# A change to a kernel

A Trainium2 kernel in raw Bass. Each change is traced through the code before it is run; then its result is given, and at the end why.

## The inputs

From the reference program:

~~~python
D_MODEL = 1024
BATCH = 1
SEQ = 256
DEPTH = 2
ROPE_THETA = 10000.0
NORM_EPS = 1e-6
NEG_INF = -1e30
FORCED_SCORE = 1e4
MLSTM_HEADS = 4
MLSTM_DH = D_MODEL // 8
MLSTM_W = MLSTM_HEADS * MLSTM_DH
MLSTM_CHUNK = 64
MLSTM_CONV = 4
MLSTM_GATE_CAP = 15.0
MOBA_HEADS = 4
MOBA_DH = D_MODEL // 8
MOBA_W = MOBA_HEADS * MOBA_DH
MOBA_BLOCK = 256
MOBA_TOPK = 3
MOBA_QCHUNK = 16
EVEN_SPLITS = (2 * MLSTM_W, 3 * MLSTM_W, 4 * MLSTM_W, 4 * MLSTM_W + 2 * MLSTM_HEADS,
               4 * MLSTM_W + 2 * MLSTM_HEADS + MOBA_W, 4 * MLSTM_W + 2 * MLSTM_HEADS + 2 * MOBA_W)
EVEN_IN = 4 * MLSTM_W + 2 * MLSTM_HEADS + 3 * MOBA_W
NSA_HEADS = 8
NSA_GROUPS = 2
NSA_REP = NSA_HEADS // NSA_GROUPS
NSA_DH = D_MODEL // 8
NSA_W = NSA_HEADS * NSA_DH
NSA_KV_W = NSA_GROUPS * NSA_DH
CMP_LEN = 32
CMP_STRIDE = 16
CMP_HIDDEN = 256
SEL_BLOCK = 64
SEL_TOPN = 8
WINDOW = 512
NSA_QCHUNK = 32
ODD_IN = NSA_W + 6 * NSA_KV_W + 3 * NSA_HEADS
MOE_GROUPS = 4
MOE_EXPERTS_PER_GROUP = 4
~~~

The reference program's inputs, by name, type and shape:

~~~text
x: float32 [1, 256, 1024]
mix_norm_0: float32 [1024]
w_in_0: float32 [1024, 3592]
mlstm_conv_0: float32 [4, 1024]
mlstm_gate_b_0: float32 [8]
mlstm_head_norm_0: float32 [512]
w_out_0: float32 [1024, 1024]
ffn_norm_0: float32 [1024]
router_group_0: float32 [1024, 4]
router_group_b_0: float32 [4]
router_expert_0: float32 [1024, 16]
router_expert_b_0: float32 [16]
moe_w1_0: float32 [16, 1024, 256]
moe_w3_0: float32 [16, 1024, 256]
moe_w2_0: float32 [16, 256, 1024]
mix_norm_1: float32 [1024]
w_in_1: float32 [1024, 2584]
nsa_cmp_pos_1: float32 [2, 32, 128]
nsa_cmp_k1_1: float32 [4096, 256]
nsa_cmp_k2_1: float32 [256, 128]
nsa_cmp_v1_1: float32 [4096, 256]
nsa_cmp_v2_1: float32 [256, 128]
w_out_1: float32 [1024, 1024]
ffn_norm_1: float32 [1024]
router_group_1: float32 [1024, 4]
router_group_b_1: float32 [4]
router_expert_1: float32 [1024, 16]
router_expert_b_1: float32 [16]
moe_w1_1: float32 [16, 1024, 256]
moe_w3_1: float32 [16, 1024, 256]
moe_w2_1: float32 [16, 256, 1024]
final_norm: float32 [1024]
~~~

## The kernel

This version passes the check below. Parts that the changes do not touch are left out, as marked.

~~~python
import concourse.bass as bass
from concourse import mybir
from contextlib import ExitStack
P = 128
T = 256
TT = T // P
D = 1024
KD = D // P
DH = 128
SCALE = float(DH) ** -0.5
EPS = 1e-6
NEG = -1e30
MH = 4
GATE_CAP = 15.0
CONV = 4
NG, REP, NH = 2, 4, 8
CMP_LEN, CMP_STRIDE, CMP_HID = 32, 16, 256
NCMP = (T - CMP_LEN) // CMP_STRIDE + 1
QUARTER = P // 4
GROUPS, PER_GROUP = 4, 4
EXPERTS = GROUPS * PER_GROUP
HID = D // 4
CAP = 64
LOGITS = GROUPS + EXPERTS
NSLOT = 12
SLOT = 2048
PAIRS = EXPERTS // 2
PAIR_LOADS = 6
S2 = 2 * CAP
BANK = 512
ARENA = 16640
# ... lines 32 to 38 stand in the diff
    _at += _n
NCONST = _at
N_FIRST = CONST_COLS["ones"][0]
class Jobs:
    def __init__(self, filled, emptied):
        self.filled_sem, self.emptied_sem = filled, emptied
        self.n_filled, self.n_emptied = [0] * 8, [0] * 8
        self.last = [None] * 8
        self.at = {}
        self.next = 0
    def plan(self, name, emptied=None, bank=None):
# ... lines 50 to 53 left out
        if emptied is None:
            self.n_emptied[bank] += 1
            emptied = (self.emptied_sem[bank], self.n_emptied[bank])
        self.at[name] = dict(bank=bank, filled=(self.filled_sem[bank], self.n_filled[bank]), emptied=emptied,
                             before=self.last[bank])
        self.last[bank] = emptied
def hybrid_kernel(nc, A, out):
# ... lines 61 to 65 left out
    AX = mybir.AxisListType.X
    ds = bass.ds
    ctx = ExitStack()
    with ctx:
# ... lines 70 to 90 left out
        arena = sb("arena", [P, ARENA])
        def C(name, rows=P):
            a, n = CONST_COLS[name]
            return const[0:rows, a:a + n]
        ident = C("ident")
# ... lines 96 to 117 left out
        rope_raw = view(8 * T, (8, T))
# ... lines 119 to 126 left out
        acols = view(16, (4, MH))
# ... lines 128 to 140 left out
        posm = view(TT * EXPERTS, (TT, EXPERTS))
# ... lines 142 to 156 left out
        q_raw = view(NH * T, (NH, T))
        kk_raw = view(4 * T, (4, T))
# ... lines 159 to 166 left out
        vcmp = view(NG * DH, parts=NCMP)
# ... lines 168 to 184 left out
        vec_step, act_step, pool_step = sem("vec_step"), sem("act_step"), sem("pool_step")
# ... lines 186 to 199 left out
        gates_ready, pads_zeroed, gelu_done, pc_exp_in, pc_exp_out, pc_ready = (
            sem("gates_ready"), sem("pads_zeroed"), sem("gelu_done"), sem("pc_exp_in"), sem("pc_exp_out"),
# ... lines 202 to 222 left out
        W0 = MH * DH
        Z0 = ([("qk", i, 256 * i) for i in range(4)]
              + [("vm", i, 2 * W0 + 256 * i) for i in range(2)]
              + [("rope", i, 4 * W0 + 2 * MH + 256 * i) for i in range(4)]
              + [("om", i, 3 * W0 + 256 * i) for i in range(2)]
              + [("vb", i, 6 * W0 + 2 * MH + 256 * i) for i in range(2)])
        QW, KW = NH * DH, NG * DH
        Z1 = ([("cmp", 0, QW), ("cmp", 1, QW + KW)]
              + [("rope", i, 256 * i) for i in range(4)]
              + [("rope", 4, QW + 2 * KW), ("rope", 5, QW + 4 * KW)]
              + [("vsw", 0, QW + 3 * KW), ("vsw", 1, QW + 5 * KW)])
        N_Z0, N_Z1, N_MOE = len(Z0), len(Z1), 3 * EXPERTS
# ... lines 235 to 244 left out
            return n % NSLOT
        def loads_before(n):
            return n // NSLOT
        jobs = Jobs(bank_filled, bank_emptied)
        def plan_norm(n):
            for j in range(4):
                jobs.plan(("x", n, j))
        def plan_out(layer):
            for i in range(4):
# ... lines 254 to 267 stand in the diff
            elif kind == "mN":
                jobs.plan((kind, *i), emptied=(lstm_sq, i[0] + 1))
            else:
                jobs.plan((kind, *i) if i else kind)
        plan_out(0)
        def plan_moe(layer):
            n = 1 + 2 * layer
            for j in range(4):
                jobs.plan(("x", n, j), bank=j)
            jobs.plan(("part", layer), bank=2)
            jobs.plan(("logits", layer), bank=3)
            jobs.plan(("pos", layer), bank=2)
            jobs.next = 0
# ... lines 281 to 293 stand in the diff
            else:
                jobs.plan((kind, *i) if i else kind)
        for i in range(4):
            jobs.plan(("cT", i))
        for hd in range(NH + 1):
            if hd + 1 < NH:
                jobs.plan(("aS", 1, 2 * hd + 2))
                jobs.plan(("aS", 1, 2 * hd + 3))
            if hd < NH:
                jobs.plan(("aT", 1, 2 * hd))
                jobs.plan(("aT", 1, 2 * hd + 1))
            if hd >= 1:
                jobs.plan(("aO", 1, hd - 1))
# ... lines 307 to 311 left out
        def open_bank(pe, name):
            if jobs.at[name]["before"] is not None:
                pe.wait_ge(*jobs.at[name]["before"])
            return bank(name)
        def fill(ins, name):
            ins.then_inc(jobs.at[name]["filled"][0], 1)
        def wait_filled(eng, name):
            eng.wait_ge(*jobs.at[name]["filled"])
            return bank(name)
        def emptied(ins, name):
            ins.then_inc(jobs.at[name]["emptied"][0], 1)
        def wait_emptied(eng, name):
            eng.wait_ge(*jobs.at[name]["emptied"])
        def mm(o, lhsT, rhs, first=True, last=True):
            return nc.tensor.matmul(o, lhsT, rhs, start=first, stop=last)
        def flip(o, i):
            n = i.shape[0]
            return nc.tensor.transpose(o, i, ident[0:n, 0:n])
# ... lines 330 to 349 left out
        def _(sp):
# ... lines 351 to 357 left out
            def load(n, dst, src):
                sp.dma_start(dst, src).then_inc(slot_loaded[slot_of(n)], 16)
            def wait_used(n):
# ... lines 361 to 375 left out
                elif name == "cmp":
                    if i % 4 < 3:
                        sp.wait_ge(cmp_used, 3 * (i // 4) + i % 4 + 1)
                    else:
                        sp.wait_ge(*jobs.at[("cmp1", i // 4)]["filled"])
# ... lines 381 to 397 left out
            def pair_loads(layer, n, pair):
                for c in range(PAIR_LOADS):
# ... lines 400 to 402 left out
                    dst = ring[:, slot_of(n + c):slot_of(n + c) + 1, :]
                    if k == KD:
                        src = w.rearrange("e (p k) n -> p e (k n)", k=k)[:, ds(e, 1), :]
                    else:
                        src = w.rearrange("e (k p) n -> p e k n", k=k)[:, ds(e, 1), :, :]
                        dst = dst.rearrange("p e (k n) -> p e k n", k=k)
                    yield c, dst, src
            def load_moe(layer):
# ... lines 411 to 423 left out
                with sp.If(nx > 0):
                    sp.wait_ge(y_filled, PAIRS * (layer + 1))
                    with sp.Fori(0, nx) as r:
                        with sp.Fori(0, PAIRS) as pair:
                            sp.wait_ge(more_pe[layer], (r * PAIRS + pair) * MORE_STEPS + 1)
                            for c, dst, src in pair_loads(layer, n0, pair):
                                sp.dma_start(dst, src).then_inc(more_loaded[layer], 16)
# ... lines 431 to 445 left out
            for i in range(N_Z0):
# ... lines 447 to 451 left out
                if i == N_Z0 - 3:
                    for dst, src in small + small2:
                        sp.dma_start(dst, src).then_inc(small_loaded, 16)
# ... lines 455 to 477 left out
        def _(pool):
            steps = [0]
            def step(ins):
                steps[0] += 1
                ins.then_inc(pool_step, 1)
                pool.wait_ge(pool_step, steps[0])
            nc.gpsimd.memset(v_ext[:, :, :, DH:DH + 1], 1.0).then_inc(ones_set, 1)
# ... lines 485 to 494 left out
                nc.gpsimd.tensor_tensor(rstd[:, n, :], rstd[:, n, :], C("power")[:, 0:TT], ALU.pow)\
                    .then_inc(rstd_ready, 1)
            def rope(layer, i, raw, cosd):
# ... lines 498 to 507 left out
            nc.gpsimd.tensor_scalar(gate_bias[:, :], gate_bias[:, :], 1.0 / GATE_CAP, 1.0, ALU.mult,
                                    ALU.mult).then_inc(bias_scaled, 1)
# ... lines 510 to 514 left out
            nc.gpsimd.tensor_tensor(small0[:, 4, :], small0[:, 3, :], C("power"), ALU.pow).then_inc(lstm_rstd, 1)
# ... lines 516 to 518 left out
            for i in range(2):
                wait_emptied(pool, ("z", 0, [k for k, z in enumerate(Z0) if z[0] == "om"][i]))
                o = og[:, :, 256 * i:256 * i + 256]
                g = head_gain[:, 256 * i:256 * i + 256].unsqueeze(1).to_broadcast([P, TT, 256])
                nc.gpsimd.tensor_tensor(o, o, g, ALU.mult).then_inc(og_ready, 1)
# ... lines 524 to 554 left out
            for kv in range(2):
                nc.gpsimd.memset(blocks[kv][:, :, NG * NCMP:QUARTER], 0.0).then_inc(pads_zeroed, 1)
            for i in range(6):
                raw = q_raw[:, 2 * i:2 * i + 2, :] if i < 4 else kk_raw[:, 2 * i - 8:2 * i - 6, :]
# ... lines 559 to 566 left out
        def _(act):
            steps = [0]
            def step(ins):
                steps[0] += 1
                ins.then_inc(act_step, 1)
                act.wait_ge(act_step, steps[0])
# ... lines 573 to 622 left out
            b = wait_filled(act, "gate0")
# ... lines 624 to 628 left out
            wait_emptied(act, "gate0")
# ... lines 630 to 664 left out
            def lstm_num(hd):
                b = wait_filled(act, ("mN", hd))
# ... lines 667 to 755 left out
            def copy_raw(i):
                dst = q_raw[:, 2 * i:2 * i + 2, :] if i < 4 else kk_raw[:, 2 * i - 8:2 * i - 6, :]
# ... lines 758 to 763 left out
            for kv in range(2):
                b = wait_filled(act, ("fold", kv))
                nc.scalar.activation(gelu_t[kv].rearrange("p a b -> p (a b)"), b[:, 0:2 * NG * NCMP],
                                     ACT.Gelu_apprx_tanh).then_inc(gelu_done, 1)
# ... lines 768 to 772 left out
            copy_out(gate_part, ("gp", 1), lambda b: b[:, 0:T])
# ... lines 774 to 776 left out
            b = wait_filled(act, "gate1")
            emptied(nc.scalar.activation(gates.rearrange("p t h c -> p (t h c)"), b[:, 0:TT * 3 * NH], ACT.Sigmoid),
                    "gate1")
# ... lines 780 to 783 left out
            for i in range(4):
                copy_out(pcT[i], ("cT", i), lambda b: b[0:NCMP, :])
            for hd in range(NH + 1):
# ... lines 787 to 789 left out
                if hd < NH:
                    copy_out(probsT1[2 * hd % 4], ("aT", 1, 2 * hd), lambda b: b[:, 0:384])
                if hd >= 1:
                    copy_out(yT[:, hd - 1, :], ("aO", 1, hd - 1), lambda b: b[:, 0:T])
# ... lines 794 to 796 left out
        def _(vec):
            steps = [0]
            def step(ins):
                steps[0] += 1
                ins.then_inc(vec_step, 1)
                vec.wait_ge(vec_step, steps[0])
            V = nc.vector
            def norm(n):
                vec.wait_ge(rstd_ready, n + 1)
                V.tensor_scalar(hs[:, 1, :], h[:, 1, :], rstd[:, n, 1:2], None, ALU.mult).then_inc(hsV_ready, 1)
                for j in (0, 2):
                    b = wait_filled(vec, ("x", n, j))
                    if n == 0 and j == 0:
                        vec.wait_ge(params_loaded, 16 * N_PARAMS)
                    if n == 1 and j == 0:
                        vec.wait_ge(small_loaded, 16 * N_SMALL)
                    for k in (2 * j, 2 * j + 1):
# ... lines 814 to 826 stand in the diff
                else:
                    dst = q_rot[:, 2 * i:2 * i + 2, :] if i < 4 else kk_rot[:, 2 * i - 8:2 * i - 6, :]
                V.tensor_tensor(dst.rearrange("p a b -> p (a b)"), sn, rope_cos[i % 2], ALU.add).then_inc(rope_ready, 1)
            def scores(layer, u):
                k, r = useq(layer, u), u % NPROB
                b = wait_filled(vec, ("aS", layer, u))
                if u >= NPROB:
                    vec.wait_ge(*jobs.at[("aT", layer, u - NPROB)]["filled"])
                for t, (a, z) in enumerate(((0, 128), (128, 384))):
                    ins = V.tensor_tensor_reduce(out=probs[r][:, a:z], in0=b[:, a:z], in1=C("mask_ts")[:, a:z],
                                                 scale=1.0, scalar=-3e38, op0=ALU.add, op1=ALU.max,
                                                 accum_out=amax[:, r, t:t + 1])
                emptied(ins, ("aS", layer, u))
                wait_emptied(vec, ("aS", layer, u))
                V.tensor_scalar(abias[:, r, :], amax[:, r, :], -SCALE, None, ALU.mult).then_inc(abias_ready, 1)
# ... lines 842 to 847 left out
            emptied(V.tensor_copy(cols[:, :], b[:, 0:96]), "cols")
            wait_emptied(vec, "cols")
            for i in range(4):
                if i == 2:
# ... lines 852 to 854 left out
                    step(V.tensor_tensor_scan(neg_f, one_row, rows0[1][:, T:2 * T], 0.0, ALU.mult, ALU.add))
                    step(V.scalar_tensor_tensor(out=a_row, in0=rows0[0][:, 0:T], scalar=GATE_CAP, in1=neg_f,
                                                op0=ALU.mult, op1=ALU.add))
# ... lines 858 to 860 left out
                if i == 3:
                    b = wait_filled(vec, "acols")
                    emptied(V.tensor_copy(acols.rearrange("p a b -> p (a b)"), b[:, 0:16]), "acols")
                    wait_emptied(vec, "acols")
                vec.wait_ge(conv_seeded, i + 1)
                b = bank(("z", 0, i))
                for j in range(CONV - 2, -1, -1):
                    s = CONV - 1 - j
                    for k in (2 * i, 2 * i + 1):
                        a = (k - 2 * i) * T
                        ins = V.scalar_tensor_tensor(out=qkT[:, k, s:T], in0=b[:, a:a + T - s],
                                                     scalar=cols[:, j * 8 + k:j * 8 + k + 1], in1=qkT[:, k, s:T],
                                                     op0=ALU.mult, op1=ALU.add)
                        if j:
                            ins.then_inc(vec_step, 1)
                            steps[0] += 1
                    if j:
                        vec.wait_ge(vec_step, steps[0])
                emptied(ins, ("z", 0, i))
            def lstm_arg(hd):
                b = wait_filled(vec, ("mB", hd // 2))
                a = (hd % 2) * T
                V.scalar_tensor_tensor(out=arg[hd % 2][:, 0:T], in0=C("mask_sT"), scalar=acols[:, 0, hd:hd + 1],
                                       in1=b[:, a:a + T], op0=ALU.add, op1=ALU.subtract)
                V.scalar_tensor_tensor(out=arg[hd % 2][:, T:384], in0=C("mask_sT")[:, 0:P],
                                       scalar=acols[:, 1, hd:hd + 1], in1=b[:, a + P:a + T],
                                       op0=ALU.add, op1=ALU.subtract).then_inc(arg_ready, 1)
            def lstm_weights(hd):
                b = wait_filled(vec, ("mS", hd))
                vec.wait_ge(decay_ready, hd + 1)
                if hd >= 2:
                    vec.wait_ge(*jobs.at[("mN", hd - 2)]["filled"])
                emptied(V.scalar_tensor_tensor(out=lstm_pT[hd % 2], in0=b[:, 0:384], scalar=SCALE, in1=arg[hd % 2],
                                               op0=ALU.mult, op1=ALU.mult), ("mS", hd))
            for hd in (0, 2):
                lstm_arg(hd)
                lstm_arg(hd + 1)
                lstm_weights(hd)
                lstm_weights(hd + 1)
            vec.wait_ge(lstm_sq, MH)
            den = num[:, :, :, DH]
            th = [small0[:, i, :].rearrange("p (t h) -> p t h", t=TT) for i in range(8)]
            step(V.scalar_tensor_tensor(out=th[1], in0=den, scalar=-1.0, in1=den, op0=ALU.mult, op1=ALU.max))
            step(V.tensor_tensor(th[1], th[1], acols[:, 2:4, :], ALU.max))
            step(V.reciprocal(small0[:, 2, :], small0[:, 1, :]))
# ... lines 906 to 912 stand in the diff
                sums(0, u)
                sums(0, u + 1)
            vec.wait_ge(lstm_rstd, 1)
            step(V.tensor_tensor(small0[:, 5, :], small0[:, 4, :], small0[:, 2, :], ALU.mult))
            vec.wait_ge(og_ready, 2)
            for hd in range(MH):
                for t in range(TT):
                    o = og[:, t, hd * DH:(hd + 1) * DH]
                    ins = V.scalar_tensor_tensor(out=o, in0=num[:, t, hd, 0:DH],
                                                 scalar=small0[:, 5, t * MH + hd:t * MH + hd + 1], in1=o,
                                                 op0=ALU.mult, op1=ALU.mult)
                if hd % 2:
                    ins.then_inc(lstm_y, 1)
            b = wait_filled(vec, ("yt", 0))
            emptied(V.tensor_copy(yT[:, 0:2, :].rearrange("p a b -> p (a b)"), b), ("yt", 0))
            def add_out(layer):
                for i in range(4):
                    b = wait_filled(vec, ("o", layer, i))
                    piece = h[:, i // 2, (i % 2) * BANK:(i % 2 + 1) * BANK]
                    V.tensor_tensor(piece, b, piece, ALU.add).then_inc(h_updated, 1)
            add_out(0)
            def moe(layer):
# ... lines 935 to 937 left out
                def wide(a, n):
                    return a.unsqueeze(2).to_broadcast([P, TT, n])
                gl, el = lg[:, :, 0:GROUPS], lg[:, :, GROUPS:LOGITS]
                desc = C("desc").unsqueeze(1).to_broadcast([P, TT, EXPERTS])
                b = wait_filled(vec, ("logits", layer))
                bias = router_b[layer][:, :].unsqueeze(1).to_broadcast([P, TT, LOGITS])
                emptied(V.tensor_tensor(lg, b[:, 0:TT * LOGITS].rearrange("p (t n) -> p t n", t=TT), bias, ALU.add),
# ... lines 945 to 947 left out
                def first_of_max(hot, vals, mx, n, tmp):
                    step(V.tensor_reduce(mx, vals, AX, ALU.max))
                    step(V.tensor_tensor(tmp, vals, wide(mx, n), ALU.is_equal))
                    step(V.tensor_tensor(tmp, tmp, desc[:, :, EXPERTS - n:EXPERTS], ALU.mult))
                    step(V.tensor_reduce(wm, tmp, AX, ALU.max))
                    step(V.tensor_tensor(hot, tmp, wide(wm, n), ALU.is_equal))
                first_of_max(g4[0], gl, gmax, GROUPS, g4[2])
                V.tensor_tensor(g4[1], gl, wide(gmax, GROUPS), ALU.subtract).then_inc(r_exp_in, 1)
                step(V.tensor_scalar(g4[2], g4[0], 1.0, -NEG, ALU.subtract, ALU.mult))
                pen = g4[2].unsqueeze(3).to_broadcast([P, TT, GROUPS, PER_GROUP])
                for t in range(TT):
                    ins = V.tensor_tensor(e16[0][:, t, :].rearrange("p (g x) -> p g x", g=GROUPS),
                                          el[:, t, :].rearrange("p (g x) -> p g x", g=GROUPS), pen[:, t], ALU.add)
                step(ins)
                first_of_max(e16[1], e16[0], m1, EXPERTS, e16[4])
                step(V.scalar_tensor_tensor(out=e16[0], in0=e16[1], scalar=2 * NEG, in1=e16[0],
                                            op0=ALU.mult, op1=ALU.add))
                first_of_max(e16[2], e16[0], m2, EXPERTS, e16[4])
                V.tensor_tensor(sel, e16[1], e16[2], ALU.add).then_inc(sel_ready, 1)
                V.tensor_tensor(dif, m2, m1, ALU.subtract).then_inc(r_exp_in, 1)
                b = wait_filled(vec, ("pos", layer))
# ... lines 969 to 978 stand in the diff
                            ins = V.tensor_scalar(pick[b][:, t, i * CAP:(i + 1) * CAP], C("iota"),
                                                  posm[:, t, ds(pair * 2 + i, 1)], None, ALU.is_equal)
                    return ins
                def build_wpick(pair, b):
                    for t in range(TT):
                        for i in range(2):
                            e = pair * 2 + i
                            ins = V.tensor_scalar(wpick[b][:, t, i * CAP:(i + 1) * CAP], C("iota"),
                                                  posm[:, t, ds(e, 1)], comb[:, t, ds(e, 1)], ALU.is_equal, ALU.mult)
                    return ins
                def gathered(b):
                    g = norm_gain[:, 1 + 2 * layer, :].unsqueeze(2).to_broadcast([P, KD, S2])
                    return V.tensor_tensor(xg[b], bank_ap(0, 2).rearrange("p (k s) -> p k s", k=KD), g, ALU.mult)
                def weigh_slots(b):
                    V.tensor_scalar(slot_hot[b], turned[b][:, HID:HID + T], 0.0, None, ALU.is_gt)
                    return V.tensor_reduce(slot_w[b], turned[b][:, HID:HID + T], AX, ALU.max)
                def rest(b):
                    return V.scalar_tensor_tensor(out=y_rest, in0=bank_ap(0, 2), scalar=slot_w[b], in1=y_part[0],
                                                  op0=ALU.mult, op1=ALU.subtract)
                def gated():
# ... lines 999 to 1004 stand in the diff
                                       in1=cf[0:1, 2:3], op0=ALU.is_gt, op1=ALU.add).then_inc(count_ready, 1)
                vec.wait_ge(r_exp_out, 2 * layer + 1)
                step(V.tensor_reduce(gsum, g4[1], AX, ALU.add))
                step(V.reciprocal(gw, gsum))
                vec.wait_ge(r_exp_out, 2 * layer + 2)
                step(V.tensor_scalar(w1, dif, 1.0, None, ALU.add))
                step(V.reciprocal(w2, w1))
                step(V.tensor_tensor(w1, w2, gw, ALU.mult))
                step(V.tensor_tensor(w2, w1, dif, ALU.mult))
                step(V.tensor_tensor(e16[1], e16[1], wide(w1, EXPERTS), ALU.mult))
                step(V.tensor_tensor(e16[2], e16[2], wide(w2, EXPERTS), ALU.mult))
                step(V.tensor_tensor(comb, e16[1], e16[2], ALU.add))
# ... lines 1017 to 1044 left out
                nx = vec.value_load(count_i[layer][0:1, 0:1], min_val=0, max_val=T // CAP - 1)
                with vec.If(nx > 0):
                    vec.wait_ge(scattered, PAIRS * (layer + 1))
                    with vec.Fori(0, nx) as r:
                        V.tensor_scalar(posm, posm, -float(CAP), None, ALU.add).then_inc(more_base[layer], 1)
                        with vec.Fori(0, PAIRS) as pair:
# ... lines 1051 to 1066 left out
                            V.tensor_scalar(y_part[0], bank_ap(0, 2), slot_w[0], None, ALU.mult)\
# ... lines 1068 to 1076 left out
                if layer == 0:
                    vec.wait_ge(sq_done, 2 * 3)
                    step(V.tensor_copy(h[:, 1, :], bank_ap(6, 2)))
            moe(0)
            norm(2)
            for kv in range(2):
                b = wait_filled(vec, ("z", 1, kv)).rearrange("p (g n b) -> p b g n", g=NG, b=CMP_STRIDE)
                for half in range(CMP_LEN // CMP_STRIDE):
                    c = MH * 8 + kv * CMP_LEN + half * CMP_STRIDE
                    for g in range(NG):
                        pos = cols[:, c:c + CMP_STRIDE].unsqueeze(2).to_broadcast([P, CMP_STRIDE, NCMP])
                        ins = V.tensor_tensor(blocks[kv][:, half * CMP_STRIDE:(half + 1) * CMP_STRIDE,
                                                         g * NCMP:(g + 1) * NCMP],
# ... lines 1090 to 1096 stand in the diff
            bv = b[:, 0:TT * NH * NCMP].rearrange("p (t h n) -> p t h n", t=TT, h=NH)
            for t in range(TT):
                ins = V.tensor_tensor(pc[:, t], bv[:, t], add[:, t].unsqueeze(1).to_broadcast([P, NH, NCMP]), ALU.add)
            emptied(ins, "cS")
            wait_emptied(vec, "cS")
            pcr = pc.rearrange("p t h n -> p (t h) n")
            s0, s1, s2 = [a.rearrange("p t h -> p (t h)") for a in pcs]
            def per_head(a):
# ... lines 1105 to 1111 stand in the diff
            step(ins)
# ... lines 1113 to 1119 stand in the diff
            for u in range(2):
                scores(1, u)
            for u in range(2):
                sums(1, u)
            for hd in range(NH):
                if hd + 1 < NH:
                    scores(1, 2 * hd + 2)
                    scores(1, 2 * hd + 3)
                b = wait_filled(vec, ("aT", 1, 2 * hd + 1))
                emptied(V.tensor_copy(probsT1[(2 * hd + 1) % 4], b[:, 0:384]), ("aT", 1, 2 * hd + 1))
# ... lines 1130 to 1135 left out
            for i in range(4):
                V.scalar_tensor_tensor(out=h[:, i // 2, (i % 2) * BANK:(i % 2 + 1) * BANK], in0=bank_ap(4 + i),
                                       scalar=rstd[:, NX - 1, i // 2:i // 2 + 1],
                                       in1=final_gain[:, (i % 2) * BANK:(i % 2 + 1) * BANK],
                                       op0=ALU.mult, op1=ALU.mult).then_inc(out_ready, 1)
        @block.tensor
        def _(pe):
# ... lines 1143 to 1146 left out
            def norm(n):
                pe.wait_ge(hsA_ready, n + 1)
                pe.wait_ge(hsV_ready, n + 1)
                for j in range(4):
                    b = open_bank(pe, ("x", n, j))
# ... lines 1152 to 1155 left out
                    fill(ins, ("x", n, j))
# ... lines 1157 to 1159 left out
            def project(layer, i, natural):
                n = z_load(layer, i)
                name = ("z", layer, i)
                wait_slot(n)
                w = slot(n, KD)
                b = open_bank(pe, name)
                for c in range(2):
                    for k in range(KD):
                        if natural:
                            ins = mm(b[:, c * 256:c * 256 + 256], xT[:, k, c * P:(c + 1) * P], w[:, k, :],
                                     k == 0, k == KD - 1)
                        else:
# ... lines 1172 to 1187 stand in the diff
                mm(b[:, 0:P], q[:, 0:P], k[:, 0:P])
                fill(mm(b[:, P:384], q[:, P:T], k[:, 0:T]), ("aS", layer, u))
            def attn_flip(layer, u):
                pe.wait_ge(aprob_ready, useq(layer, u))
                b = open_bank(pe, ("aT", layer, u))
                for i in range(3):
                    ins = flip(b[:, i * P:(i + 1) * P], probs[u % NPROB][:, i * P:(i + 1) * P])
                fill(ins, ("aT", layer, u))
            def attn_values(b, layer, u, first, last):
                wait_emptied(pe, ("aT", layer, u))
                _, _, v, _ = unit(layer, u)
                pT = (probsT0, probsT1)[layer][u % 4]
                mm(b[:, 0:T], v[0], pT[:, 0:T], first, False)
                return mm(b[:, P:T], v[1], pT[:, T:384], False, last)
            def out_proj(layer):
                for j in range(4):
# ... lines 1204 to 1206 left out
                    for i in range(4):
                        t, half = i // 2, i % 2
                        b = open_bank(pe, ("o", layer, i)) if j == 0 else bank(("o", layer, i))
                        for k in range(2):
                            ins = mm(b, yT[:, 2 * j + k, t * P:(t + 1) * P], w[:, k, half * BANK:(half + 1) * BANK],
                                     j == 0 and k == 0, j == 3 and k == 1)
                        if j == 3:
                            fill(ins, ("o", layer, i))
# ... lines 1215 to 1219 left out
            b = open_bank(pe, "cols")
            fill(flip(b[:, 0:96], cols_raw[:, :]), "cols")
            wait_xT(0)
            def gate_parts(layer):
# ... lines 1224 to 1226 left out
                b = open_bank(pe, ("gp", layer))
# ... lines 1228 to 1231 left out
            def gate_rows():
                wait_emptied(pe, ("gp", 0))
# ... lines 1234 to 1246 left out
            def lstm_maxima(i):
                b = open_bank(pe, ("mB", i))
                for a in range(2):
                    hd = 2 * i + a
                    ins = mm(b[:, a * T:(a + 1) * T], C("head_row", MH)[:, hd * P:(hd + 1) * P], row[2])
                fill(ins, ("mB", i))
            def lstm_scores(hd):
                if hd == 0:
                    pe.wait_ge(qk_ready, 4)
                b = open_bank(pe, ("mS", hd))
                q, k = qkT[:, hd, :], qkT[:, MH + hd, :]
                mm(b[:, 0:T], k[:, 0:P], q)
                fill(mm(b[:, T:384], k[:, P:T], q[:, P:T]), ("mS", hd))
            def lstm_values(hd):
                wait_emptied(pe, ("mS", hd))
                if hd == 0:
                    for i in range(2):
                        wait_emptied(pe, ("z", 0, [k for k, z in enumerate(Z0) if z[0] == "vm"][i]))
                b = open_bank(pe, ("mN", hd))
                w = lstm_pT[hd % 2]
                E1 = DH + 1
                mm(b[:, 0:E1], w[:, 0:P], v_ext[:, 0, hd, :])
                mm(b[:, E1:2 * E1], w[:, P:T], v_ext[:, 0, hd, :], True, False)
                fill(mm(b[:, E1:2 * E1], w[:, T:384], v_ext[:, 1, hd, :], False, True), ("mN", hd))
            def lstm_turn(i):
                pe.wait_ge(lstm_y, 2)
                b = open_bank(pe, ("yt", i))
                for a in range(2):
                    for t in range(TT):
                        hd = 2 * i + a
                        ins = flip(b[:, a * T + t * P:a * T + (t + 1) * P], og[:, t, hd * DH:(hd + 1) * DH])
                fill(ins, ("yt", i))
            for kind, *i in Z0_ORDER:
                if kind == "z":
                    project(0, *i, Z0[i[0]][0] in ("om", "vm", "vb"))
                elif kind == "gp":
                    gate_parts(*i)
                elif kind == "gate0":
                    gate_rows()
                    pe.wait_ge(const_loaded, 16)
                elif kind == "acols":
                    columns()
                elif kind == "mB":
                    lstm_maxima(*i)
                elif kind == "mS":
# ... lines 1292 to 1299 stand in the diff
                    attn_scores(0, *i)
                elif kind == "aT":
                    attn_flip(0, *i)
                elif kind == "yt":
                    lstm_turn(*i)
                else:
                    if i[0] == 0:
                        for a in range(2):
                            wait_emptied(pe, ("z", 0, [k for k, z in enumerate(Z0) if z[0] == "vb"][a]))
                    b = open_bank(pe, ("aO", 0, *i))
                    fill(attn_values(b, 0, *i, True, True), ("aO", 0, *i))
            for hd in range(MH):
                wait_emptied(pe, ("aO", 0, hd))
            for i in range(2):
                wait_emptied(pe, ("yt", i))
            out_proj(0)
            def moe(layer):
# ... lines 1317 to 1319 left out
                def seed(i):
                    if BEFORE_ACC[layer][4 + i] is not None:
                        pe.wait_ge(*BEFORE_ACC[layer][4 + i])
                    mm(bank_ap(4 + i), ident, h[:, i // 2, (i % 2) * BANK:(i % 2 + 1) * BANK])
# ... lines 1324 to 1330 left out
                b = open_bank(pe, ("part", layer))
                for k in range(KD):
                    q = (k % 4) * QUARTER
                    ins = mm(b[q:q + QUARTER, 0:T], router_w[layer][:, k, :], xT[:, k, :], k < 4, k >= 4)
                fill(ins, ("part", layer))
                wait_emptied(pe, ("part", layer))
                b = open_bank(pe, ("logits", layer))
                for t in range(TT):
                    ins = mm(b[:, t * LOGITS:(t + 1) * LOGITS], logit_part[:, t * P:(t + 1) * P],
                             C("fold")[:, 0:LOGITS])
# ... lines 1341 to 1395 left out
                def steps(p, b, more, n, first=False, last=False):
# ... lines 1397 to 1440 left out
                with pe.If(nx > 0):
                    mm(bank_ap(2)[:, 0:EXPERTS], C("ones"), sel[:, 0, :]).then_inc(more_pe[layer], 1)
# ... lines 1443 to 1457 left out
                    mm(bank_ap(2)[:, 0:EXPERTS], C("ones"), sel[:, 0, :]).then_inc(more_done[layer], 1)
# ... lines 1459 to 1461 left out
            def compress(kv):
# ... lines 1463 to 1465 left out
                b = open_bank(pe, ("cmp1", kv))
                for i in range(4):
# ... lines 1468 to 1470 left out
                    for l in range(8):
                        q = (l % 4) * QUARTER
                        ins = mm(b[q:q + QUARTER, 0:CMP_HID], blocks[kv][:, 8 * i + l, :], w[:, l, :],
# ... lines 1474 to 1476 left out
                fill(ins, ("cmp1", kv))
            def fold(kv):
                wait_emptied(pe, ("cmp1", kv))
                b = open_bank(pe, ("fold", kv))
                for c in range(2):
                    ins = mm(b[:, c * NG * NCMP:(c + 1) * NG * NCMP], cmp_part[kv][:, c * P:(c + 1) * P], C("fold"))
                fill(ins, ("fold", kv))
            def compressed_keys():
                pe.wait_ge(gelu_done, 1)
                b = open_bank(pe, "kcmp")
                for c in range(2):
                    ins = mm(b[:, 0:NG * NCMP], w_cmp2[:, 0, c, :], gelu_t[0][:, c, :], c == 0, c == 1)
                fill(ins, "kcmp")
            def compressed_values():
                pe.wait_ge(gelu_done, 2)
                b = open_bank(pe, "vcmp")
                for g in range(NG):
                    for c in range(2):
                        ins = mm(b[0:NCMP, g * DH:(g + 1) * DH], gelu_t[1][:, c, g * NCMP:(g + 1) * NCMP],
                                 w_cmp2[:, 1, c, :], c == 0, c == 1)
                fill(ins, "vcmp")
            def compressed_scores():
                wait_emptied(pe, "kcmp")
                b = open_bank(pe, "cS")
                for t in range(TT):
                    for hd in range(NH):
                        c = (t * NH + hd) * NCMP
                        g = hd // REP
                        ins = mm(b[:, c:c + NCMP], q_raw[:, hd, t * P:(t + 1) * P], kcmpT[:, g * NCMP:(g + 1) * NCMP])
                fill(ins, "cS")
            def branch_gates():
                wait_emptied(pe, ("gp", 1))
                b = open_bank(pe, "gate1")
                for t in range(TT):
                    ins = mm(b[:, t * 3 * NH:(t + 1) * 3 * NH], gate_part[:, t * P:(t + 1) * P], C("fold")[:, 0:3 * NH])
                fill(ins, "gate1")
# ... lines 1513 to 1520 stand in the diff
                    fold(*i)
                elif kind == "kcmp":
                    compressed_keys()
                elif kind == "vcmp":
                    compressed_values()
                elif kind == "cS":
                    compressed_scores()
                elif kind == "gp":
                    gate_parts(1)
                elif kind == "gate1":
                    branch_gates()
                elif i[0] == 0:
# ... lines 1533 to 1537 left out
            for i in range(4):
                b = open_bank(pe, ("cT", i))
                for a in range(2):
                    for t in range(TT):
                        ins = flip(b[0:NCMP, a * T + t * P:a * T + (t + 1) * P], pc[:, t, 2 * i + a, :])
                fill(ins, ("cT", i))
            wait_emptied(pe, "vcmp")
            for i, z in enumerate(Z1):
                if z[0] == "vsw":
                    wait_emptied(pe, ("z", 1, i))
            for hd in range(NH + 1):
# ... lines 1549 to 1554 left out
                if hd >= 1:
                    last = hd - 1
                    b = open_bank(pe, ("aO", 1, last))
# ... lines 1558 to 1561 left out
                    fill(mm(b[:, 0:T], vcmp[:, g * DH:(g + 1) * DH],
                            pcT[last // 2][:, (last % 2) * T:(last % 2 + 1) * T], False, True), ("aO", 1, last))
            for hd in range(NH):
                wait_emptied(pe, ("aO", 1, hd))
            out_proj(1)
            moe(1)
def _constants():
    import numpy as np
    r = np.arange(P)
    t = {}
# ... lines 1572 to 1578 stand in the diff
    t["mask_ts"] = np.concatenate([tri.T, zero, tri.T], 1)
    half = DH // 2
# ... lines 1581 to 1588 stand in the diff
    ok = end[None, :] <= np.arange(T)[:, None]
    ok = np.concatenate([ok[i * P:(i + 1) * P] for i in range(TT)], 1)
    t["cmp_add"] = np.where(ok, 0.0, NEG)
    t["cmp_keep"] = ok
    t["power"] = np.full((P, 8), -0.5)
    t["fold"] = r[:, None] % QUARTER == np.arange(NG * NCMP)[None, :]
    return np.concatenate([np.asarray(t[n], np.float32) for n in CONST_COLS], 1)
_INS = ["x", "mix_norm_0", "w_in_0", "mlstm_conv_0", "mlstm_gate_b_0", "mlstm_head_norm_0", "w_out_0", "ffn_norm_0",
        "router_group_0", "router_group_b_0", "router_expert_0", "router_expert_b_0", "moe_w1_0", "moe_w3_0",
        "moe_w2_0", "mix_norm_1", "w_in_1", "nsa_cmp_pos_1", "nsa_cmp_k1_1", "nsa_cmp_k2_1", "nsa_cmp_v1_1",
        "nsa_cmp_v2_1", "w_out_1", "ffn_norm_1", "router_group_1", "router_group_b_1", "router_expert_1",
        "router_expert_b_1", "moe_w1_1", "moe_w3_1", "moe_w2_1", "final_norm"]
def kernel(**inputs):
# ... lines 1602 to 1607 left out
    for name in _INS + ["const"]:
        a = _constants() if name == "const" else _np.ascontiguousarray(inputs[name])
        arrays[f"in_{name}_dram"] = a
        A[name] = nc.dram_tensor(f"in_{name}_dram", a.shape, _mybir.dt.from_np(a.dtype), kind="ExternalInput").ap()
    out = nc.dram_tensor("out_0_dram", (1, T, D), _mybir.dt.float32, kind="ExternalOutput").ap()
# ... lines 1613 to 1615 left out
~~~

## The check

Each version is built for the chip and then run in the instruction-level simulator with its race detector on. The run must end, and the outputs must be finite and agree with the reference within bounds. A version can fail by a data race, a semaphore race, a deadlock, NaN or inf, wrong values, a read of memory that it has not written, or a refusal by the build. The simulator fills memory that was never written with NaN and refuses most reads of bytes that still belong to an earlier tile.

## Change 1, to the kernel above

~~~diff
--- before.py
+++ after.py
@@ -32,7 +32,7 @@
 N_PARAMS, N_GATE0, N_SMALL = 3, 2, 16
 CONST_COLS = {}
 _at = 0
-for _name, _n in (("ident", P), ("power", 8), ("fold", NG * NCMP), ("ones", P), ("before", P), ("swap", P), ("mask_sT", T), ("mask_ts", 384),
+for _name, _n in (("ident", P), ("power", 8), ("fold", NG * NCMP), ("ones", P), ("before", P), ("mask_sT", T), ("mask_ts", 384),
                   ("cos", T), ("sin", T), ("iota", CAP), ("desc", EXPERTS), ("head_row", MH * P),
                   ("cmp_add", TT * NCMP), ("cmp_keep", TT * NCMP)):
     CONST_COLS[_name] = (_at, _n)
@@ -254,14 +254,13 @@
                 jobs.plan(("o", layer, i), emptied=(h_updated, 4 * layer + i + 1))
         plan_norm(0)
         jobs.plan("cols")
-        Z0_ORDER = [("z", 0), ("gp", 0), ("z", 1), ("gate0",), ("z", 2), ("acols",), ("z", 3), ("z", 4), ("mB", 0), ("z", 5),
-                    ("mS", 0), ("mS", 1), ("z", 6), ("mN", 0), ("mN", 1), ("mB", 1), ("mS", 2), ("mS", 3),
-                    ("z", 7), ("mN", 2), ("mN", 3), ("z", 8), ("swap", 0), ("swap", 1), ("z", 9), ("swap", 2),
-                    ("z", 10), ("swap", 3), ("z", 11), ("aS", 0), ("aS", 1), ("z", 12), ("aS", 2), ("aS", 3),
-                    ("aT", 0), ("aT", 1), ("z", 13), ("aT", 2), ("aT", 3), ("yt", 0), ("yt", 1),
-                    ("aO", 0), ("aO", 1), ("aO", 2), ("aO", 3)]
+        Z0_ORDER = [("z", 0), ("gp", 0), ("z", 1), ("gate0",), ("z", 2), ("acols",), ("z", 3), ("z", 4), ("mB", 0),
+                    ("z", 5), ("mS", 0), ("mS", 1), ("z", 6), ("mN", 0), ("mN", 1), ("mB", 1), ("mS", 2), ("mS", 3),
+                    ("z", 7), ("mN", 2), ("mN", 3), ("z", 8), ("z", 9), ("z", 10), ("z", 11), ("aS", 0), ("aS", 1),
+                    ("z", 12), ("aS", 2), ("aS", 3), ("aT", 0), ("aT", 1), ("z", 13), ("aT", 2), ("aT", 3),
+                    ("yt", 0), ("yt", 1), ("aO", 0), ("aO", 1), ("aO", 2), ("aO", 3)]
         for kind, *i in Z0_ORDER:
-            if kind in ("z", "swap", "aS", "aT", "aO"):
+            if kind in ("z", "aS", "aT", "aO"):
                 jobs.plan((kind, 0, *i))
             elif kind == "mB":
                 jobs.plan((kind, *i), emptied=(arg_ready, 2 * i[0] + 2))
@@ -281,13 +280,11 @@
         plan_moe(0)
         BEFORE_ACC = [list(jobs.last)]
         plan_norm(2)
-        Z1_ORDER = [("z", 0), ("z", 1), ("z", 2), ("cmp1", 0), ("cmp1", 1), ("fold", 0), ("fold", 1),
-                    ("z", 3), ("swap", 0), ("kcmp",), ("vcmp",), ("z", 4), ("swap", 1), ("z", 5), ("swap", 2),
-                    ("z", 6), ("swap", 3), ("cS",), ("gp", 1), ("z", 7), ("gate1",), ("swap", 4), ("swap", 5),
-                    ("z", 8),
-                    ("aS", 0), ("aS", 1), ("z", 9)]
+        Z1_ORDER = [("z", 0), ("z", 1), ("z", 2), ("cmp1", 0), ("cmp1", 1), ("fold", 0), ("fold", 1), ("z", 3),
+                    ("kcmp",), ("vcmp",), ("z", 4), ("z", 5), ("z", 6), ("cS",), ("gp", 1), ("z", 7), ("gate1",),
+                    ("z", 8), ("aS", 0), ("aS", 1), ("z", 9)]
         for kind, *i in Z1_ORDER:
-            if kind in ("z", "swap", "aS"):
+            if kind in ("z", "aS"):
                 jobs.plan((kind, 1, *i))
             elif kind == "fold":
                 jobs.plan((kind, *i), emptied=(gelu_done, i[0] + 1))
@@ -814,13 +811,20 @@
                         a = (k - 2 * j) * T
                         ins = V.tensor_scalar(xT[:, k, :], b[:, a:a + T], norm_gain[:, n, k:k + 1], None, ALU.mult)
                     emptied(ins, ("x", n, j))
-            def swap(layer, i):
-                b = wait_filled(vec, ("swap", layer, i))
-                s = C("sin").unsqueeze(1).to_broadcast([P, 2, T])
+            def rotate(layer, i):
+                z = [k for k, zz in enumerate((Z0, Z1)[layer]) if zz[0] == "rope"][i]
+                wait_emptied(vec, ("z", layer, z))
+                if layer == 0:
+                    raw = rope_raw[:, 2 * i:2 * i + 2, :]
+                else:
+                    raw = q_raw[:, 2 * i:2 * i + 2, :] if i < 4 else kk_raw[:, 2 * i - 8:2 * i - 6, :]
                 sn = rope_sin[i % 2]
-                emptied(V.tensor_tensor(sn.rearrange("p (a b) -> p a b", a=2), b.rearrange("p (a b) -> p a b", a=2), s,
-                                        ALU.mult), ("swap", layer, i))
-                wait_emptied(vec, ("swap", layer, i))
+                half = DH // 2
+                for a in range(2):
+                    src, dst = slice(a * half, (a + 1) * half), slice((1 - a) * half, (2 - a) * half)
+                    s = C("sin")[src].unsqueeze(1).to_broadcast([half, 2, T])
+                    ins = V.tensor_tensor(sn[dst].rearrange("p (a b) -> p a b", a=2), raw[src], s, ALU.mult)
+                step(ins)
                 vec.wait_ge(cos_done, 4 * layer + i + 1)
                 if layer == 0:
                     dst = rope_out[:, 2 * i:2 * i + 2, :]
@@ -906,7 +910,7 @@
             step(V.tensor_tensor(small0[:, 3, :], small0[:, 0, :], small0[:, 2, :], ALU.mult))
             V.tensor_tensor(small0[:, 3, :], small0[:, 3, :], small0[:, 2, :], ALU.mult).then_inc(denom_sq, 1)
             for i in range(4):
-                swap(0, i)
+                rotate(0, i)
             for u in (0, 2):
                 scores(0, u)
                 scores(0, u + 1)
@@ -969,10 +973,7 @@
                 step(V.scalar_tensor_tensor(out=posm, in0=b[:, 0:TT * EXPERTS].rearrange("p (t n) -> p t n", t=TT),
                                             scalar=1.0, in1=sel, op0=ALU.add, op1=ALU.mult))
                 cf = count_f[layer]
-                V.tensor_reduce(cf[0:1, 0:1], b[0:1, 2 * EXPERTS:3 * EXPERTS], AX, ALU.max).then_inc(vec_step, 1)
-                steps[0] += 1
-                step(V.tensor_scalar(posm, posm, -1.0, None, ALU.add))
-                emptied(V.tensor_scalar(cf[0:1, 1:2], cf[0:1, 0:1], float(CAP), None, ALU.is_gt), ("pos", layer))
+                emptied(V.tensor_reduce(cf[0:1, 0:1], b[0:1, 2 * EXPERTS:3 * EXPERTS], AX, ALU.max), ("pos", layer))
                 def build_pick(pair, b):
                     for t in range(TT):
                         for i in range(2):
@@ -999,6 +1000,7 @@
                     return V.tensor_tensor(hdn, bank_ap(2)[:, HID:2 * HID], silu_t, ALU.mult)
                 build_pick(0, 0).then_inc(picked, 1)
                 wait_emptied(vec, ("pos", layer))
+                step(V.tensor_scalar(cf[0:1, 1:2], cf[0:1, 0:1], float(CAP), None, ALU.is_gt))
                 step(V.scalar_tensor_tensor(out=cf[0:1, 2:3], in0=cf[0:1, 0:1], scalar=2.0 * CAP, in1=cf[0:1, 1:2],
                                             op0=ALU.is_gt, op1=ALU.add))
                 V.scalar_tensor_tensor(out=count_i[layer][0:1, 0:1], in0=cf[0:1, 0:1], scalar=3.0 * CAP,
@@ -1090,7 +1092,9 @@
                                               b[:, :, g, half:half + NCMP], pos, ALU.add)
                 emptied(ins, ("z", 1, kv))
             for i in range(4):
-                swap(1, i)
+                if i == 3:
+                    vec.wait_ge(gelu_done, 2)
+                rotate(1, i)
             b = wait_filled(vec, "cS")
             add = C("cmp_add").rearrange("p (t n) -> p t n", t=TT)
             keep = C("cmp_keep").rearrange("p (t n) -> p t n", t=TT)
@@ -1105,7 +1109,7 @@
                 return a.unsqueeze(2).to_broadcast([P, TT * NH, NCMP])
             step(V.tensor_reduce(s0, pcr, AX, ALU.max))
             V.tensor_tensor(pcr, pcr, per_head(s0), ALU.subtract).then_inc(pc_exp_in, 1)
-            swap(1, 4)
+            rotate(1, 4)
             vec.wait_ge(pc_exp_out, 1)
             for t in range(TT):
                 ins = V.tensor_tensor(pc[:, t], pc[:, t], keep[:, t].unsqueeze(1).to_broadcast([P, NH, NCMP]), ALU.mult)
@@ -1113,7 +1117,7 @@
             step(V.tensor_reduce(s0, pcr, AX, ALU.add))
             step(V.tensor_scalar(s1, s0, 1e-30, None, ALU.max))
             step(V.reciprocal(s2, s1))
-            swap(1, 5)
+            rotate(1, 5)
             wait_emptied(vec, "gate1")
             step(V.tensor_tensor(pcs[2], pcs[2], gates[:, :, :, 0], ALU.mult))
             V.tensor_tensor(pcr, pcr, per_head(s2), ALU.mult).then_inc(pc_ready, 1)
@@ -1172,16 +1176,6 @@
                             ins = mm(b[:, c * T:(c + 1) * T], w[:, k, c * P:(c + 1) * P], xT[:, k, :],
                                      k == 0, k == KD - 1)
                 fill(ins, name)
-            def swap(layer, i):
-                Z = (Z0, Z1)[layer]
-                z = [k for k, zz in enumerate(Z) if zz[0] == "rope"][i]
-                wait_emptied(pe, ("z", layer, z))
-                if layer == 0:
-                    raw = rope_raw[:, 2 * i:2 * i + 2, :]
-                else:
-                    raw = q_raw[:, 2 * i:2 * i + 2, :] if i < 4 else kk_raw[:, 2 * i - 8:2 * i - 6, :]
-                b = open_bank(pe, ("swap", layer, i))
-                fill(mm(b, C("swap"), raw.rearrange("p a b -> p (a b)")), ("swap", layer, i))
             def attn_scores(layer, u):
                 q, k, _, _ = unit(layer, u)
                 b = open_bank(pe, ("aS", layer, u))
@@ -1292,8 +1286,6 @@
                     lstm_scores(*i)
                 elif kind == "mN":
                     lstm_values(*i)
-                elif kind == "swap":
-                    swap(0, *i)
                 elif kind == "aS":
                     if i[0] == 0:
                         pe.wait_ge(rope_ready, 4)
@@ -1513,8 +1505,6 @@
             for kind, *i in Z1_ORDER:
                 if kind == "z":
                     project(1, *i, Z1[i[0]][0] == "vsw")
-                elif kind == "swap":
-                    swap(1, *i)
                 elif kind == "cmp1":
                     compress(*i)
                 elif kind == "fold":
@@ -1572,7 +1562,6 @@
     t["ident"] = np.eye(P)
     t["ones"] = np.ones((P, P))
     t["before"] = r[:, None] < r[None, :]
-    t["swap"] = r[:, None] == (r[None, :] + DH // 2) % DH
     tri = np.where(r[:, None] > r[None, :], NEG, 0.0)
     zero = np.zeros((P, P))
     t["mask_sT"] = np.concatenate([tri, zero], 1)
@@ -1581,8 +1570,8 @@
     inv = np.float32(10000.0) ** (-(np.arange(half, dtype=np.float32) / np.float32(half)))
     ang = np.arange(T, dtype=np.float32)[None, :] * inv.astype(np.float32)[:, None]
     t["cos"] = np.concatenate([np.cos(ang), np.cos(ang)], 0)
-    t["sin"] = np.concatenate([-np.sin(ang), np.sin(ang)], 0)
-    t["iota"] = np.tile(np.arange(CAP), (P, 1))
+    t["sin"] = np.concatenate([np.sin(ang), -np.sin(ang)], 0)
+    t["iota"] = np.tile(np.arange(1, CAP + 1), (P, 1))
     t["desc"] = np.tile(np.arange(EXPERTS, 0, -1), (P, 1))
     t["head_row"] = np.repeat(r[:, None] == np.arange(MH)[None, :], P, 1)
     end = np.arange(NCMP) * CMP_STRIDE + CMP_LEN - 1
~~~

### Trace

1. The diff in order.
- CONST_COLS loses "swap" (128 columns). "ident", "power" and "fold" keep their offsets, and "ones" still starts the second part.
- Z0_ORDER loses four swap jobs and Z1_ORDER loses six, so later round-robin PSUM banks shift.
- Vector swap becomes rotate: it reads raw in SBUF, writes rope_sin[i % 2] in two 64-partition halves, and waits on the z bank's emptied semaphore.
- Layer 0 calls rotate.
- posm loses its minus 1, and the counter reduce now carries the "pos" release.
- The is_gt CAP line moves below wait_emptied.
- Layer 1 calls rotate, with a gelu_done wait at i == 3.
- PE swap and its dispatches go.
- The sin sign flips, and iota becomes 1..64.

2. Rotation arithmetic. The old matrix is 1 where r == (c + 64) % 128, so output row c was raw[(c + 64) % 128], times old sin[c]: minus for c < 64, plus above. New a = 0 has src 0:64 and dst 64:128, with s = +sin. Row 64 gets raw[0] * sin[0], as before. New a = 1 has src 64:128 and dst 0:64, with s = -sin. Row 0 gets -raw[64] * sin[64], and both halves of ang are equal. The values match.

3. Operand legality. The inputs raw[src] and C("sin")[src] both start at partition 0, or both at 64. The Trainium skill's VectorE page names two SBUF inputs starting in different quadrants as the hang ingredient; here they agree, so neither instruction is that kind. The output quadrant differs from the inputs'. Shapes are [64, 2, 256] on all three operands. Dim 0 steps one row.

4. Is raw written before Vector reads it? `wait_emptied(vec, ("z", layer, z))` is the wait the PE swap used, and it is met by the copy of that bank into raw. For layer 0, i = 0 gives z = 6 and i = 3 gives z = 9. For layer 1, i = 0 gives z = 2, i = 3 gives z = 5, and i = 5 gives z = 7. Bank counts only rise and each bank's users are chained through "before", so a later release cannot stand in for an earlier one.

5. Is sin loaded for Vector? lstm_arg already reads mask_sT from the second part after a filled mB, which PE issues after `pe.wait_ge(const_loaded, 16)`. rotate(0, 0) comes later on Vector. Closed.

6. rope_sin hazards. Both multiplies write disjoint partitions, and step waits on the second. Can the ADD read the first half stale? The skill warns that a same-engine read after write needs a semaphore, and that one intervening DVE op also removes the stale read. The first multiply has the second behind it, and the second is waited on. The multiplies at i = 2 reuse buffer 0, last read by the add of i = 0; the waited multiply of i = 1 stands between.

7. Layer 0 banks. x is 0..3 and cols is 4. Z0 jobs then run from z0 = 5 to aO3 = 45, being 41 jobs. z6 = 17 (bank 1), mN0 = 18, mN1 = 19, z9 = 27 (bank 3, behind mN1), aS0 = 30 (bank 6, behind mS3 = 22), aS3 = 34 (bank 2, behind mN... 26).
   Index 26 is z8, an Act copy, which corrects that predecessor. aT0 = 35 follows z9. yt0 = 40 follows z12 = 32. aO0 = 42 follows aS3. Every predecessor is an earlier job whose release needs nothing later on PE. Vector reaches rotate(0, 3) after z9, which needs no Vector work after lstm_weights. No cycle is visible.

8. Output banks, layer 0. o0..o3 are indices 46..49, banks 6, 7, 0, 1; formerly they were 2..5. `out_proj` holds four distinct banks, so accumulation is sound. Does moe's seed still find updated h? BEFORE_ACC[0] for bank 4 is now aO2, for bank 5 aO3, for bank 6 h_updated 1 and for bank 7 h_updated 2. Formerly banks 4 and 5 carried h_updated 3 and 4. So seed(0)'s own wait no longer proves its h piece was added. If PE norm(1) precedes the seeds, hsA_ready and hsV_ready imply all of h, because rstd needs full rows. The lines calling seed are left out; this is an open point.

9. Layer 1 banks. z0 = 4, z2 = 6, cmp1 = 7 and 8, fold = 9 and 10, z3 = 11, kcmp = 12, z6 = 16, cS = 17 (behind fold0), z7 = 19 (behind z3), gate1 = 20, aS0 = 22, z9 = 24, cT0 = 25 (behind cS). The first seven bank choices are unchanged. After cT at 28, the head loop adds 38 jobs and o is 67..70, banks 3, 4, 5, 6. BEFORE_ACC[1] for banks 4, 5, 6 is h_updated 6, 7, 8, which covers seeds 0, 1, 2, and seed 3 follows in PE order.

10. Layer 1 order. rotate(1, 0) can now run once z2 is copied, while compress still reads blocks; the old swap 0 stood behind both folds. Do rope_sin or q_rot[:, 0:6] overlap blocks or cmp_part in the arena? Those view lines are left out. The printed `vec.wait_ge(gelu_done, 2)` before i = 3 orders the last q_rot piece and everything later behind both folds. It cannot deadlock: the folds need cmp1, which needs only Vector's earlier blocks writes, Pool's pads and weights.

11. Exponential section. rotate(1, 4) needs z6, and PE projects z6 before cS, which Vector already consumed. rotate(1, 5) needs z7; its bank 3 follows z3, already copied. Both are reachable.

12. Routing. Old posm was (pos + 1) * sel - 1 against 0..63; new posm is (pos + 1) * sel against 1..64. Slot 0 is 1 == 1, slot 63 is 64 == 64, and an unselected 0 matches nothing. An extra round subtracts 64: 65 becomes 1, and unselected becomes -64. All comparisons agree.

13. Counters. posm's step finishes its bank read, then the reduce reads the bank and releases "pos". `wait_emptied(vec, ("pos", layer))` precedes the is_gt on cf, so cf[0:1, 0:1] is complete; its step precedes the read of cf[0:1, 1:2]. The removed manual vec_step pair keeps steps consistent, since both the increment and the count left together.

14. Weighing. Arithmetic, operands, counts and bank chains close. The riskiest new access is the earlier write of rope_sin and q_rot in layer 1, closed for the last piece by `vec.wait_ge(gelu_done, 2)` and unseen for the first three; the seed order is the second. No printed line shows a fault. A pass is the forecast, with a data race as the alternative.

Verdict before the run: it passes the check (chance of passing: 75 in 100).

### Result

The version failed with a data race.

~~~text
RaceCondition: Single-core race (core 0)
READ(arena) without proper synchronization with prior op WRITE(arena) which is Activation instruction #123, but this READ is only synchronized with Activation instructions through #121.
Prior Instruction I-882 : ACT Activation wait:S[bank_filled6]>=8 out=[dt.float32@arena_set+5792:[[16640, 128], [1, 512]]] in=[dt.float32@psum_set+3072:[[4096, 128], [1, 512]], 0, 1, 0] func=ActivationFunctionType.Copy  update:S[bank_emptied6]++1
Current Instruction I-3796 :  PE Matmult out=[dt.float32@psum_set+572:[[4096, 128], [1, 15]]] in=[dt.float32@arena_set+14503:[[16640, 128], [1, 15]], dt.float32@arena_set+5792:[[16640, 128], [1, 128]]] start_tensor_calc=True stop_tensor_calc=True tile_size=(128, 128) tile_position=(0, 0) 
~~~

## Trying a fix

The prior line is an Act Copy of 512 columns to arena offset 5792, from bank 6 of PSUM. The current line is a PE matmul of `compressed_scores`: output 572 is bank 1 plus 60, so t = 0, hd = 4, and its 128 columns at 5792 are `q_raw[:, 4, 0:P]`. Layer 1's z4 is job 14, bank 6, and fills heads 4 and 5. PE waits for "kcmp" but not for z4's copy; Act #121 is likely the kcmp copy. The removed PE `swap` waited for every rope z before "cS"; its waits also guarded this read. The moved wait in `rotate` holds only Vector. PE needs the releases of z2 to z5, since heads 6 and 7 of z5 have the same gap. Waits beside the read supply them; `rope_ready` would demand more than raw data.

~~~diff
--- before.py
+++ after.py
@@ -1490,4 +1490,6 @@
             def compressed_scores():
                 wait_emptied(pe, "kcmp")
+                for z in range(2, 6):
+                    wait_emptied(pe, ("z", 1, z))
                 b = open_bank(pe, "cS")
                 for t in range(TT):
~~~

The four waits cover all eight heads of `q_raw` before the first score matmul. No count or allocation changes. A deadlock is unlikely: the old swaps 0 to 3 made PE wait for the same four copies before "cS". z4's release is ordered after z2's in bank 6, so the shared semaphore stays sound. The remaining risk is a second race hidden behind this one, perhaps an arena overlap in left-out views that the swap waits also ordered. Chance of passing: 87 in 100.

The patched version passed the check.

The pass confirms the missing Act-to-PE order; the patched version was not run on a chip. The patch cures the fault. It also holds the first heads' scores for z5's copy, which they do not read; waits placed inside the `hd` loop would not hold those of t = 0. The z2 wait repeats what opening z4's bank requires, and no wait was tested alone. "every rope z before "cS"" is false: swaps 4 and 5 followed "cS". That #121 is the kcmp copy rests on left-out lines.

## Why change 1 failed

The rule comes from the code and the message: PE's read of `q_raw` must be ordered after Activation's copy into it, by a wait for that copy or for something ordered after it. Before the change, PE `swap(1, 0)` to `swap(1, 3)`, all ahead of `("cS",)`, supplied those waits.

A chip is exposed too: the Trainium skill's overview says engines synchronize only through semaphores and calls unsynced access a real hazard. Stale heads on a chip: not run.

The trace in hindsight. No step visited PE's own read of `q_raw`. Step 1 wrote "PE swap and its dispatches go" and never listed the removed `wait_emptied(pe, ("z", layer, z))`. Step 4 found that wait again on Vector, "the wait the PE swap used", and closed the matter for Vector's reads alone. Printed `compressed_scores` reads all eight heads and waits only on "kcmp", then on its bank's predecessor, which step 9 itself gave as fold0. The bank waits on z5 and z6 lead to the two cmp1 jobs, so none names z4's or z5's copy.

Step 10 noticed that the old swap 0 stood behind both folds, but asked only what Vector could now do early.

The doubts left open in steps 8 and 10 concern code that the patched version keeps; its run showed no fault there. Step 14's "No printed line shows a fault" was false. Its choice of the riskiest access was wrong too: it looked only at Vector's earlier writes and the seed order, not at what PE had stopped waiting for.

To carry over. When work moves from one engine to another and its block is deleted, list each wait the old engine loses. Then check every later access that relied on such a wait, a read or a write, and find the order that it still has. Here that access is PE's direct read of `q_raw`.
